# A change to a kernel

A Trainium2 kernel in raw Bass. Each change is traced through the code before it is run; then its result is given, and at the end why.

## The inputs

From the reference program:

~~~python
D_MODEL = 1024
BATCH = 1
SEQ = 1024
DEPTH = 1
ATT_HEADS = 8
ATT_KV_HEADS = 2
ATT_GROUP = ATT_HEADS // ATT_KV_HEADS
ATT_HEAD_DIM = 64
WINDOW = 128
ATT_BLOCK = 128
ROPE_THETA = 500000.0
ROPE_DIM = ATT_HEAD_DIM // 4
DN_HEADS = 4
DN_KEY_DIM = 128
DN_VAL_DIM = 128
DN_CONV = 4
DN_CHUNK = 64
ATT_Q_W = ATT_HEADS * ATT_HEAD_DIM
ATT_KV_W = ATT_KV_HEADS * ATT_HEAD_DIM
DN_QK_W = DN_HEADS * DN_KEY_DIM
DN_V_W = DN_HEADS * DN_VAL_DIM
DN_QKV_W = 2 * DN_QK_W + DN_V_W
MIX_W = ATT_Q_W + DN_V_W
IN_W = ATT_Q_W + 2 * ATT_KV_W + DN_QKV_W + DN_V_W + 2 * DN_HEADS
IN_SPLITS = (ATT_Q_W,
             ATT_Q_W + ATT_KV_W,
             ATT_Q_W + 2 * ATT_KV_W,
             ATT_Q_W + 2 * ATT_KV_W + DN_QKV_W,
             ATT_Q_W + 2 * ATT_KV_W + DN_QKV_W + DN_V_W,
             ATT_Q_W + 2 * ATT_KV_W + DN_QKV_W + DN_V_W + DN_HEADS)
PEER_HEADS = 8
PEER_KEYS = 128
PEER_EXPERTS = PEER_KEYS * PEER_KEYS
PEER_QDIM = 256
PEER_HALF = PEER_QDIM // 2
def setup_inputs(seed: int = 0):
    key = jax.random.key(seed)
    ks = jax.random.split(key, 17)
    f32 = jnp.float32
    def nrm(k, shape, scale):
        return jax.random.normal(k, shape, f32) * scale
    def gain(k, shape):
        return 1.0 + 0.02 * jax.random.normal(k, shape, f32)
    return {
        'x': nrm(ks[0], (BATCH, SEQ, D_MODEL), 1.0),
        'norm1_w': gain(ks[1], (DEPTH, D_MODEL)),
        'w_in': nrm(ks[2], (DEPTH, D_MODEL, IN_W), D_MODEL ** -0.5),
        'att_q_norm': gain(ks[3], (DEPTH, ATT_HEAD_DIM)),
        'att_k_norm': gain(ks[4], (DEPTH, ATT_HEAD_DIM)),
        'att_sinks': nrm(ks[5], (DEPTH, ATT_HEADS), 0.5),
        'dn_conv_w': nrm(ks[6], (DEPTH, DN_CONV, DN_QKV_W), DN_CONV ** -0.5),
        'dn_A_log': jnp.log(jax.random.uniform(ks[7], (DEPTH, DN_HEADS), f32, 1.0, 16.0)),
        'dn_dt_bias': 1.0 + 0.1 * jax.random.normal(ks[8], (DEPTH, DN_HEADS), f32),
        'dn_out_norm': gain(ks[9], (DEPTH, DN_VAL_DIM)),
        'w_out': nrm(ks[10], (DEPTH, MIX_W, D_MODEL), MIX_W ** -0.5),
        'norm2_w': gain(ks[11], (DEPTH, D_MODEL)),
        'peer_w_query': nrm(ks[12], (DEPTH, D_MODEL, PEER_HEADS * PEER_QDIM), D_MODEL ** -0.5),
        'peer_sub_keys1': nrm(ks[13], (DEPTH, PEER_KEYS, PEER_HALF), PEER_HALF ** -0.5),
        'peer_sub_keys2': nrm(ks[14], (DEPTH, PEER_KEYS, PEER_HALF), PEER_HALF ** -0.5),
        'peer_expert_down': nrm(ks[15], (DEPTH, PEER_EXPERTS, D_MODEL), D_MODEL ** -0.5),
        'peer_expert_up': nrm(ks[16], (DEPTH, PEER_EXPERTS, D_MODEL), PEER_HEADS ** -0.5),
    }
def setup_inputs(seed=0):
    import zlib
    import numpy as np
    out = dict(_drawn_inputs(seed))
    spreads = {}
    factors = {'att_q_norm': 6.416,
     'att_k_norm': 6.986,
     'att_sinks': 200.0,
     'dn_dt_bias': 37.891,
     'dn_out_norm': 9.298,
     'dn_A_log': 4.795,
     'norm2_w': 9.699}
    for name, (base, spread) in spreads.items():
        noise = np.random.default_rng([zlib.crc32(name.encode()), seed]).standard_normal(out[name].shape)
        drawn = base * np.exp(spread * noise) if base else spread * noise
        out[name] = jnp.asarray(drawn.astype(out[name].dtype))
    for name, factor in factors.items():
        out[name] = (out[name] * factor).astype(out[name].dtype)
    return out
~~~

## The kernel

This version passes the check below. Parts that the changes do not touch are left out, as marked.

~~~python
from contextlib import ExitStack
import numpy as np
import concourse.bass as bass
from concourse import mybir
F32 = mybir.dt.float32
U32 = mybir.dt.uint32
ALU = mybir.AluOpType
ACT = mybir.ActivationFunctionType
AX = mybir.AxisListType
P = 128
SEQ, D = 1024, 1024
TILES, KT = SEQ // P, D // P
AH, KVH, HD, ROPE = 8, 2, 64, 16
DH, DK, CONV = 4, 128, 4
QK_W = (AH + KVH) * HD
# ... lines 16 to 18 left out
IN_W = BETA0 + 2 * DH
CH = 512
N_IN, N_OUT, N_QRY = -(-IN_W // CH), D // CH, 4
CHUNKS = N_IN + N_OUT + N_QRY
PH, NKEY, TOPK = 8, 128, 16
SLOTS = PH * TOPK
EPS = 1e-6
LEVELS = 7
RING = 8
DOT_LEAD = 8
DIAG_LEAD = 4
HALF = SLOTS // 2
NW = 2
DIAGS = 16
NEG = -1e30
R_QK, R_DT, R_AL, R_SINK, R_DNW, R_N2 = 0, QK_W, QK_W + DH, QK_W + 2 * DH, QK_W + 2 * DH + AH, QK_W + 2 * DH + AH + DK
R_W = R_N2 + D
C_ID, C_ONE, C_TRI, C_LEV = 0, P, 2 * P, 3 * P
C_M0 = C_LEV + LEVELS * P
C_M1 = C_M0 + 2 * P
C_IOTA = C_M1 + 2 * P
C_EPS = C_IOTA + TOPK
# ... lines 41 to 47 stand in the diff
        self.sem, self.n = sem, n
    def upto(self, t, k):
        return t * self.n + k
def chunk_cols(c):
    return min(CH, IN_W - c * CH) if c < N_IN else CH
def build(nc, x_rope, weights, experts_down, experts_up, rows, cols, consts, out):
    with ExitStack() as ctx:
        def sb(name, shape, dt=F32):
            return ctx.enter_context(nc.sbuf_tensor(name, shape, dt))
        def sem(name):
            return ctx.enter_context(nc.semaphore(name))
        def steps(name, n):
            return Steps(sem(name), n)
# ... lines 61 to 67 left out
        hT = sb("hT", [P, KT, P])
        proj = sb("proj", [P, IN_W])
# ... lines 70 to 72 left out
        bufA = sb("bufA", [P, 2048])
        bufB = sb("bufB", [P, 2048])
        st = sb("st", [P, 96])
# ... lines 76 to 80 left out
        mix = sb("mix", [P, D])
        x2 = sb("x2", [P, D])
        h2 = sb("h2", [P, D])
        x2c = sb("x2c", [P, D])
# ... lines 85 to 91 stand in the diff
        gsum = sb("gsum", [P, 2, PH])
        idx = sb("idx", [P, SLOTS], U32)
        idxc = sb("idxc", [P, SLOTS], U32)
        idxu = sb("idxu", [P, SLOTS], U32)
        gatesc = sb("gatesc", [P, SLOTS])
        dots = sb("dots", [P, SLOTS])
        act_s = sb("act_s", [P, SLOTS])
        wgt = sb("wgt", [P, SLOTS])
        diag = sb("diag", [P, DIAGS, P])
        W = ctx.enter_context(nc.psum_tensor("W", [P, 6, 512], F32))
# ... lines 102 to 104 left out
        iota16 = cst[:, C_IOTA:C_IOTA + TOPK]
        eps = cst[:, C_EPS:C_EPS + 1]
        norm1 = col[:, K_N1:K_N1 + KT]
        convw = col[:, K_CONV:K_CONV + CONV * 12].rearrange("p (i b) -> p i b", i=CONV)
        keysT = col[:, K_KEYS:K_KEYS + 2 * NKEY].rearrange("p (s k) -> p s k", s=2)
# ... lines 110 to 120 left out
        qk = yflat[:, 0:QK_W]
        qk2 = yflat[:, QK_W:2 * QK_W].rearrange("p (n d) -> p n d", d=HD)
        rope_c = yflat[:, 2 * QK_W:2 * QK_W + 160].rearrange("p (n s e) -> p n s e", s=2, e=8)
        rope_s = ya[:, 0:2, 0:80].rearrange("p s (n e) -> p n s e", e=8)
        qs_s, ktok, o_sq = yb[:, 0:4, :], yb[:, 4:8, :], yb[:, 8:12, :]
        kd = ktok
        o_dn = ya[:, 0:4, :]
# ... lines 128 to 134 stand in the diff
        out_sb = mix
        def bank(b, n=4):
            return W[:, b, :].rearrange("p (n i) -> p n i", n=n)
        def flat(ap):
            return ap.rearrange("p a b -> p (a b)")
        def over_last(ap, n):
            return ap.unsqueeze(2).broadcast_to([P, ap.shape[1], n])
        def over_mid(ap, n):
            return ap.unsqueeze(1).broadcast_to([P, n, ap.shape[1]])
        consts_in = sem("consts_in")
        x_in = sem("x_in")
        w_in = [sem(f"w_in{i}") for i in range(NW)]
# ... lines 147 to 150 left out
        N1 = steps("norm1_step", 6)
        MM = steps("chunk_mm", CHUNKS)
        MV = steps("window_moved", 1)
        EV = steps("chunk_out", N_IN + N_QRY)
        AT = steps("att_step", 19)
        PT = steps("probs_t", 5)
        DN = steps("dn_step", 16)
        GT = steps("gate_step", 21)
        SG = steps("silu_gate", 1)
        CO = steps("core_step", 18)
        LV = steps("level_step", 4 * LEVELS)
        LM = steps("level_mask", LEVELS)
# ... lines 163 to 169 stand in the diff
        down_free = sem("down_free")
        gelu_done = sem("gelu_done")
        wgt_done = sem("wgt_done")
        diag_done = sem("diag_done")
        up_free = sem("up_free")
        out_ready = sem("out_ready")
        stored = sem("stored")
# ... lines 177 to 179 left out
        def interleaved(eng, segments, slots, lead=0, hand=lambda t: None, final=lambda u, t: None):
            assert len(segments) == len(SEG_SLOTS)
            for seg in segments:
                seg(0)
            hand(0)
            slots(0, 0, lead)
            final(None, 0)
            with eng.Fori(1, TILES) as t:
                k = lead
                for seg, n in zip(segments, SEG_SLOTS):
                    seg(t)
                    slots(t - 1, min(k, SLOTS), min(k + n, SLOTS))
                    k += n
                hand(t)
                slots(t, 0, lead)
                final(t - 1, t)
            slots(TILES - 1, lead, SLOTS)
            final(TILES - 1, None)
        @block.sync
        def _(sp):
# ... lines 200 to 218 stand in the diff
            for reg in (tile_no, late_no, down_no, up_no):
                pool.reg_mov(reg, DIAGS - RING if reg is up_no else 0)
            def wait_next(sem_, reg):
                pool.reg_add(reg, reg, 1)
                pool.wait_ge(consts_in, 48)
                pool.wait_ge(sem_, reg)
# ... lines 225 to 248 left out
        def _(pe):
            pe.wait_ge(consts_in, 48)
            pe.sem_inc(up_free, DIAGS)
            def chunk(t, c, dst, src):
                pe.wait_ge(w_in[c % NW], t * PER_W + 16 * (c // NW + 1))
                n = chunk_cols(c)
                wc = wring[:, c % NW, 0:KT * n].rearrange("p (k n) -> p k n", k=KT)
                for k in range(KT):
                    last = pe.matmul(dst[:, 0:n], src[:, k, :], wc[:, k, :], start=k == 0, stop=k == KT - 1)
                last.then_inc(MM.sem, 1)
            def transposes(dst, blocks):
                for j, b in enumerate(blocks):
                    last = pe.transpose(dst[:, j, :], b, ident)
# ... lines 262 to 280 stand in the diff
                    last = transposes(bank(2 + g), [proj[:, DN0 + P * b:DN0 + P * b + P]
                                                    for b in range(4 * g, 4 * g + 4)])
                last.then_inc(DN.sem, 1)
                pe.wait_ge(AT.sem, AT.upto(t, 8))
                transposes(bank(0), [flat(qk2[:, 2 * j:2 * j + 2, :]) for j in range(4)])
                pe.transpose(W[:, 1, 0:P], flat(qk2[:, AH:AH + KVH, :]), ident).then_inc(AT.sem, 1)
            def scores_seg(t):
                pe.wait_ge(AT.sem, AT.upto(t, 11))
# ... lines 289 to 294 left out
                last.then_inc(AT.sem, 1)
            def pv_seg(t):
                pe.wait_ge(AT.sem, AT.upto(t, 17))
# ... lines 298 to 309 left out
            def qk_norm_seg(t):
# ... lines 311 to 317 left out
            def decay_seg(t):
                pe.wait_ge(PT.sem, PT.upto(t, 5))
                pe.wait_ge(GT.sem, GT.upto(t, 14))
                pe.matmul(W[:, 0, 0:DH], tri, gs[:, 13, :], start=True, stop=True).then_inc(GT.sem, 1)
# ... lines 322 to 324 left out
            def core_a(t):
# ... lines 326 to 340 left out
            def level(m):
                def seg(t):
                    pe.wait_ge(LM.sem, LM.upto(t, m + 1))
                    if m:
                        pe.wait_ge(LV.sem, LV.upto(t, 4 * m))
                    else:
                        pe.wait_ge(CO.sem, CO.upto(t, 4))
                    for hh in range(DH):
                        last = pe.matmul(bank(2)[:, hh, :], lm[:, m % 2, hh, :], inv[:, hh, :], start=True, stop=True)
                    last.then_inc(LV.sem, 1)
                    pe.wait_ge(LV.sem, LV.upto(t, 4 * m + 2))
                    for hh in range(DH):
                        last = pe.matmul(bank(4)[:, hh, :], yy[:, hh, :], invT[:, hh, :], start=True, stop=True)
                    if m < LEVELS - 1:
                        for hh in range(DH):
                            last = pe.matmul(bank(3)[:, hh, :], invT[:, hh, :], yy[:, hh, :], start=True, stop=True)
                    last.then_inc(LV.sem, 1)
                return seg
            def core_b(t):
                pe.wait_ge(LV.sem, LV.upto(t, 4 * LEVELS))
# ... lines 361 to 367 left out
                    last = pe.matmul(bank(4)[:, hh, :], kd[:, hh, :], vn[:, hh, :], start=True, stop=True)
                last.then_inc(CO.sem, 1)
            def mix_seg(t):
# ... lines 371 to 405 stand in the diff
                if k0 == 0:
                    pe.wait_ge(handed_late, u + 1)
                for k in range(k0, k1):
                    pe.wait_ge(diag_done, u * SLOTS + k + 1)
                    pe.wait_ge(up_in[k % RING], u * PER_RING + 16 * (k // RING + 1))
                    for c in range(2):
                        last = pe.matmul(acc[:, c, :], diag[:, k % DIAGS, :],
                                         up_ring[:, k % RING, CH * c:CH * c + CH],
# ... lines 414 to 417 left out
        def _(act):
            act.wait_ge(consts_in, 48)
            act.activation(gs[:, 23, :], row[:, R_AL:R_AL + DH], ACT.Exp).then_inc(negA.sem, 1)
            def norm1_seg(t):
                if not isinstance(t, int):
                    act.wait_ge(idx_ready, t)
                act.wait_ge(x_in, t * 16 + 16)
                act.activation(h, xt[:, 0:D], ACT.Square, accum_out=st[:, 0:1]).then_inc(N1.sem, 1)
                act.wait_ge(N1.sem, N1.upto(t, 1))
                act.activation(st[:, 1:2], st[:, 0:1], ACT.Sqrt, bias=eps, scale=1.0 / D).then_inc(N1.sem, 1)
                act.wait_ge(N1.sem, N1.upto(t, 3))
                act.activation(h, xt[:, 0:D], ACT.Copy, scale=st[:, 2:3]).then_inc(N1.sem, 1)
# ... lines 430 to 446 stand in the diff
                    last = act.copy(cin[:, 4 * g:4 * g + 4, CONV - 1:], bank(2 + g))
                last.then_inc(DN.sem, 1)
                act.wait_ge(AT.sem, AT.upto(t, 9))
                act.copy(qT[:, :, :], bank(0)).then_inc(AT.sem, 1)
            def scores_seg(t):
                act.wait_ge(AT.sem, AT.upto(t, 16))
                for hh in range(AH):
                    act.activation(bufA[:, 256 * hh:256 * hh + 256], bufA[:, 256 * hh:256 * hh + 256], ACT.Exp,
                                   bias=st[:, 40 + hh:41 + hh], accum_out=st[:, 56 + hh:57 + hh])
                act.activation(st[:, 64:72], st[:, 48:56], ACT.Exp).then_inc(AT.sem, 1)
            def pv_seg(t):
# ... lines 458 to 461 left out
            def qk_norm_seg(t):
# ... lines 463 to 465 left out
                act.activation(yb[:, 0:8, :], ya[:, 0:8, :], ACT.Square).then_inc(DN.sem, 1)
                act.wait_ge(DN.sem, DN.upto(t, 12))
                act.activation(yb[:, 0:8, :], W[:, 2:4, :].rearrange("p b (n i) -> p (b n) i", n=4), ACT.Sqrt,
                               bias=eps).then_inc(DN.sem, 1)
# ... lines 470 to 472 left out
                act.copy(vtok, bank(5)).then_inc(SG.sem, 1)
            def decay_seg(t):
                act.wait_ge(GT.sem, GT.upto(t, 3))
                act.activation(gs[:, 3, :], gs[:, 2, :], ACT.Exp)
                act.activation(gs[:, 4, :], proj[:, BETA0:BETA0 + DH], ACT.Exp, scale=-1.0).then_inc(GT.sem, 1)
# ... lines 478 to 481 left out
                act.activation(gs[:, 17:20, :], gs[:, 14:17, :], ACT.Exp).then_inc(GT.sem, 1)
            def none(t):
                pass
            def level(m):
                def seg(t):
                    act.wait_ge(LV.sem, LV.upto(t, 4 * m + 1))
                    act.copy(yy[:, :, :], bank(2)).then_inc(LV.sem, 1)
                return seg
            def core_b(t):
                act.wait_ge(CO.sem, CO.upto(t, 7))
                act.copy(vn[:, :, :], bank(2)).then_inc(CO.sem, 1)
                act.wait_ge(CO.sem, CO.upto(t, 11))
                act.activation(o_sq, o_dn, ACT.Square).then_inc(CO.sem, 1)
                act.wait_ge(CO.sem, CO.upto(t, 13))
                act.activation(gs[:, 21, :], gs[:, 20, :], ACT.Sqrt, bias=eps, scale=1.0 / DK).then_inc(CO.sem, 1)
            def mix_seg(t):
                act.wait_ge(OU.sem, OU.upto(t, 1))
                for g in range(2):
                    last = act.copy(hT[:, 4 * g:4 * g + 4, :], bank(g))
                last.then_inc(OU.sem, 1)
            def norm2_seg(t):
                act.wait_ge(OU.sem, OU.upto(t, 3))
                act.activation(h, x2[:, :], ACT.Square, accum_out=st[:, 80:81]).then_inc(OU.sem, 1)
                act.wait_ge(OU.sem, OU.upto(t, 4))
                act.activation(st[:, 81:82], st[:, 80:81], ACT.Sqrt, bias=eps, scale=1.0 / D).then_inc(OU.sem, 1)
                act.wait_ge(OU.sem, OU.upto(t, 8))
# ... lines 508 to 526 stand in the diff
                    act.activation(act_s[:, k:k + 2], dots[:, k:k + 2], ACT.Gelu).then_inc(gelu_done, 1)
                    act.wait_ge(gelu_done, u * (SLOTS // 2) + k // 2 + 1)
                    for j in (k, k + 1):
                        act.activation(wgt[:, j:j + 1], act_s[:, j:j + 1], ACT.Copy,
                                       scale=gatesc[:, j:j + 1]).then_inc(wgt_done, 1)
                    act.wait_ge(wgt_done, u * SLOTS + k + 2)
                    for j in (k, k + 1):
# ... lines 534 to 547 stand in the diff
            def wait_before_max(stage, t, k):
                if isinstance(t, int):
                    dve.wait_ge(stage.sem, stage.upto(t, k))
                    return
                dve.reg_mul(level_reg, t, stage.n)
                dve.reg_add(level_reg, level_reg, k)
                dve.wait_ge(consts_in, 48)
                dve.wait_ge(stage.sem, level_reg)
# ... lines 556 to 559 left out
            dve.wait_ge(consts_in, 48)
            dve.wait_ge(negA.sem, 1)
            dve.tensor_scalar(gs[:, 22, :], gs[:, 23, :], -1.0, None, ALU.mult).then_inc(negA.sem, 1)
            dve.wait_ge(negA.sem, 2)
            dve.wait_ge(cleared, 4)
            def norm1_seg(t):
                dve.wait_ge(N1.sem, N1.upto(t, 2))
                dve.reciprocal(st[:, 2:3], st[:, 1:2]).then_inc(N1.sem, 1)
                dve.wait_ge(N1.sem, N1.upto(t, 5))
# ... lines 569 to 571 left out
                last.then_inc(N1.sem, 1)
            def none(t):
                pass
            def qk_seg(t):
                dve.wait_ge(AT.sem, AT.upto(t, 1))
                dve.tensor_reduce(st[:, 10:20], h[:, 0:QK_W].rearrange("p (n d) -> p n d", d=HD), AX.X,
                                  ALU.add).then_inc(AT.sem, 1)
                dve.wait_ge(AT.sem, AT.upto(t, 3))
                dve.reciprocal(st[:, 30:40], st[:, 20:30]).then_inc(AT.sem, 1)
                dve.wait_ge(AT.sem, AT.upto(t, 4))
                qk3 = qk.rearrange("p (n d) -> p n d", d=HD)
                dve.tensor_tensor(qk3, proj[:, 0:QK_W].rearrange("p (n d) -> p n d", d=HD),
                                  over_last(st[:, 30:40], HD), ALU.mult).then_inc(AT.sem, 1)
                dve.wait_ge(AT.sem, AT.upto(t, 5))
# ... lines 586 to 612 left out
            def softmax_seg(t):
# ... lines 614 to 632 left out
            def conv_seg(t):
# ... lines 634 to 652 left out
            def qk_norm_seg(t):
# ... lines 654 to 659 left out
            def decay_seg(t):
# ... lines 661 to 706 left out
            def core_a(t):
# ... lines 708 to 714 left out
                dve.tensor_tensor(lt, lt, bank(1), ALU.mult).then_inc(CO.sem, 1)
# ... lines 716 to 722 left out
                dve.tensor_tensor(rr, vb, ks_s, ALU.subtract).then_inc(CO.sem, 1)
                dve.tensor_tensor(kd, ktok, over_last(gs[:, 17, :], P), ALU.mult)
            def level(m):
                def seg(t):
                    if m < LEVELS - 1:
                        masked(t, m + 1).then_inc(LM.sem, 1)
                    dve.wait_ge(LV.sem, LV.upto(t, 4 * m + 3))
                    if m < LEVELS - 1:
                        dve.tensor_tensor(inv, inv, bank(3), ALU.subtract)
                    dve.tensor_tensor(invT, invT, bank(4), ALU.subtract).then_inc(LV.sem, 1)
                return seg
            def core_b(t):
                dve.wait_ge(CO.sem, CO.upto(t, 9))
                dve.tensor_tensor(o_dn, qs_s, bank(3), ALU.add)
                dve.tensor_tensor(state[:, :, :], state[:, :, :], over_last(gs[:, 18, :], P),
                                  ALU.mult).then_inc(CO.sem, 1)
                dve.wait_ge(CO.sem, CO.upto(t, 10))
                dve.tensor_tensor(state[:, :, :], state[:, :, :], bank(4), ALU.add).then_inc(CO.sem, 1)
                dve.wait_ge(CO.sem, CO.upto(t, 12))
                dve.tensor_reduce(gs[:, 20, :], o_sq, AX.X, ALU.add).then_inc(CO.sem, 1)
                dve.wait_ge(CO.sem, CO.upto(t, 14))
                dve.reciprocal(gs[:, 20, :], gs[:, 21, :]).then_inc(CO.sem, 1)
                dve.wait_ge(CO.sem, CO.upto(t, 15))
                dve.tensor_tensor(o_dn, o_dn, over_last(gs[:, 20, :], P), ALU.mult).then_inc(CO.sem, 1)
                dve.wait_ge(CO.sem, CO.upto(t, 16))
                dve.tensor_tensor(o_dn, o_dn, over_mid(dn_w, DH), ALU.mult).then_inc(CO.sem, 1)
                dve.wait_ge(CO.sem, CO.upto(t, 17))
                dve.tensor_tensor(mix[:, 512:D], flat(o_dn), proj[:, GATE0:BETA0], ALU.mult).then_inc(CO.sem, 1)
            def out_seg(t):
                dve.wait_ge(MM.sem, MM.upto(t, N_IN + N_OUT))
                dve.tensor_tensor(x2[:, :], xt[:, 0:D], flat(W[:, 2:4, :]), ALU.add).then_inc(OU.sem, 1)
            def norm2_seg(t):
                dve.wait_ge(OU.sem, OU.upto(t, 5))
                dve.reciprocal(st[:, 82:83], st[:, 81:82]).then_inc(OU.sem, 1)
                dve.wait_ge(OU.sem, OU.upto(t, 6))
# ... lines 758 to 846 stand in the diff
                    down = down_ring[:, k % RING, :]
                    dve.tensor_tensor_reduce(out=down, in0=down, in1=h2c[:, :], scale=1.0, scalar=0.0,
                                             op0=ALU.mult, op1=ALU.add, accum_out=dots[:, k:k + 1]).then_inc(down_free, 1)
            def hand(t):
                if not isinstance(t, int):
                    dve.wait_ge(down_free, t * SLOTS + RING)
                    dve.wait_ge(wgt_done, t * SLOTS)
                dve.wait_ge(idx_ready, t + 1)
                dve.tensor_copy(idxc[:, :], idx[:, :])
                dve.tensor_copy(idxu[:, 0:HALF], idx[:, 0:HALF])
                dve.tensor_copy(gatesc[:, :], flat(gates[:, :, :]))
                dve.tensor_copy(h2c[:, :], h2[:, :]).then_inc(handed, 1)
                dve.wait_ge(handed, t + 1)
# ... lines 860 to 865 stand in the diff
                    dve.tensor_copy(idxu[:, HALF:SLOTS], idx[:, HALF:SLOTS])
                    dve.tensor_copy(x2c[:, :], x2[:, :]).then_inc(handed_late, 1)
            dve.sem_inc(down_free, RING)
            interleaved(dve, segments, slots, DOT_LEAD, hand, final)
def kernel(x, norm1_w, w_in, att_q_norm, att_k_norm, att_sinks, dn_conv_w, dn_A_log, dn_dt_bias, dn_out_norm,
# ... lines 871 to 884 left out
    def chunks(w):
        out_ = np.zeros((-(-w.shape[1] // CH), P, KT * CH), np.float32)
        for c in range(out_.shape[0]):
            part = w[:, c * CH:(c + 1) * CH]
# ... lines 889 to 911 left out
~~~

## The check

Each version is built for the chip and then run in the instruction-level simulator with its race detector on. The run must end, and the outputs must be finite and agree with the reference within bounds. A version can fail by a data race, a semaphore race, a deadlock, NaN or inf, wrong values, a read of memory that it has not written, or a refusal by the build. The simulator fills memory that was never written with NaN and refuses most reads of bytes that still belong to an earlier tile. The race detector takes semaphore waits and drains, with what follows from them, as order. Queue order serves between TensorE's matmuls and transposes, except in the row-tile case below; on another engine it does not order a compute instruction's write after an earlier compute instruction's read, whatever the distance. It also counts as data races, when nothing orders them, two engines on one PSUM bank and 32-partition quadrant, reads included; two matmuls from different row tiles of one tiling mode into one bank and quadrant; and two Pool instructions in which different Q7 cores both read or both write the same 16 partitions, the cores being counted from each operand's start partition. A wait on an engine's compute instruction covers its earlier compute instructions. Most reads of SBUF or PSUM bytes last written under another tensor's name are refused, padding included.

## Change 1, to the kernel above

~~~diff
--- before.py
+++ after.py
@@ -41,7 +41,8 @@
 C_W = C_EPS + 1
 K_N1, K_CONV, K_KEYS = 0, KT, KT + CONV * 12
 K_W = K_KEYS + 2 * NKEY
-SEG_SLOTS = [4, 6, 6, 4, 6, 4, 4, 4, 4] + [4] * LEVELS + [4, 4, 6, 2, 8, 6, 4, 4, 4, 4, 12]
+SEG_SLOTS = ([4, 2] + [4] * N_IN + [4, 6, 4, 4, 6, 4] + [2] * LEVELS + [4, 4, 2, 4, 4]
+             + [4] * N_QRY + [4, 8, 8, 2])
 assert sum(SEG_SLOTS) == SLOTS and all(n % 2 == 0 for n in SEG_SLOTS)
 class Steps:
     def __init__(self, sem, n):
@@ -85,7 +86,7 @@
         h2c = sb("h2c", [P, D])
         v16 = sb("v16", [P, 2 * PH, TOPK])
         i16 = sb("i16", [P, 2 * PH, TOPK], U32)
-        top = sb("top", [P, PH, TOPK])
+        top_s = sb("top_s", [P, PH, TOPK])
         sel = sb("sel", [P, PH, TOPK], U32)
         sab = sb("sab", [P, 2, SLOTS], U32)
         gates = sb("gates", [P, PH, TOPK])
@@ -128,7 +129,6 @@
         dec = proj[:, 0:512].rearrange("p (h i) -> p h i", h=DH)
         lm = proj[:, DN0:DN0 + 1024].rearrange("p (n h i) -> p n h i", n=2, h=DH)
         intra = proj[:, DN0 + 1024:DN0 + 1536].rearrange("p (h i) -> p h i", h=DH)
-        sc2 = proj[:, 0:2048].rearrange("p (n k) -> p n k", k=NKEY)
         sabf = mix[:, 0:256].rearrange("p (s m) -> p s m", s=2)
         pick = mix[:, 256:512].rearrange("p (s m) -> p s m", s=2)
         i16f = mix[:, 512:768].rearrange("p (n k) -> p n k", k=TOPK)
@@ -163,7 +163,8 @@
         OU = steps("out_step", 9)
         QT = steps("query_t", 2 * N_QRY)
         SC = steps("key_scores", N_QRY)
-        TK = steps("topk_step", 20)
+        TK = steps("topk_step", 15 * N_QRY)
+        SM = steps("gate_softmax", 4)
         idx_ready = sem("idx_ready")
         handed = sem("handed")
         handed_late = sem("handed_late")
@@ -200,19 +201,45 @@
             sp.dma_start(cst[:, :], consts).then_inc(consts_in, 16)
             sp.dma_start(row[:, :], rows.broadcast_to([P, R_W])).then_inc(consts_in, 16)
             sp.dma_start(col[:, :], cols).then_inc(consts_in, 16)
-            def loads(t):
-                tok = slice(0, P) if isinstance(t, int) else bass.ds(t * P, P)
-                if not isinstance(t, int):
-                    sp.wait_ge(OU.sem, OU.upto(t - 1, 3))
+            counted = sp.alloc_register("counted")
+            def wait_apart(sem_, t, n, k):
+                if isinstance(t, int):
+                    sp.wait_ge(sem_, t * n + k)
+                    return
+                sp.reg_mul(counted, t, n)
+                sp.reg_add(counted, counted, k)
+                sp.wait_ge(consts_in, 48)
+                sp.wait_ge(sem_, counted)
+            def load_x(t):
+                tok = slice(t * P, t * P + P) if isinstance(t, int) else bass.ds(t * P, P)
                 sp.dma_start(xt[:, :], x_rope[tok, :]).then_inc(x_in, 16)
-                for c in range(CHUNKS):
-                    if not (isinstance(t, int) and c < NW):
+            def load_chunks(t, chunks, first=False):
+                for c in chunks:
+                    if not first:
                         sp.wait_ge(MM.sem, MM.upto(t, c - NW + 1))
                     n = chunk_cols(c)
                     sp.dma_start(wring[:, c % NW, 0:KT * n], weights[c, :, 0:KT * n]).then_inc(w_in[c % NW], 16)
-            loads(0)
-            with sp.Fori(1, TILES) as t:
-                loads(t)
+            def next_tile(t):
+                wait_apart(OU.sem, t, OU.n, 3)
+                load_x(t + 1)
+                load_chunks(t + 1, range(NW))
+            def store_before(t):
+                u = t - 1
+                tok = slice(u * P, u * P + P) if isinstance(u, int) else bass.ds(u * P, P)
+                wait_apart(out_ready, t, 1, 0)
+                sp.dma_start(out[tok, :], out_sb[:, :]).then_inc(stored, 16)
+                wait_apart(stored, t, 16, 0)
+            load_x(0)
+            load_chunks(0, range(NW), first=True)
+            load_chunks(0, range(NW, CHUNKS))
+            next_tile(0)
+            with sp.Fori(1, TILES - 1) as t:
+                load_chunks(t, range(NW, CHUNKS))
+                next_tile(t)
+                store_before(t)
+            load_chunks(TILES - 1, range(NW, CHUNKS))
+            store_before(TILES - 1)
+            store_before(TILES)
         @block.gpsimd
         def _(pool):
             tile_no, late_no, down_no, up_no = (pool.alloc_register(n) for n in ("tile_no", "late_no", "down_no", "up_no"))
@@ -262,19 +289,18 @@
                 return last
             def norm1_seg(t):
                 if not isinstance(t, int):
-                    pe.wait_ge(TK.sem, TK.upto(t - 1, 4))
+                    pe.wait_ge(idx_ready, t)
                 pe.wait_ge(N1.sem, N1.upto(t, 4))
                 transposes(bank(0), [h[:, P * j:P * j + P] for j in range(4)])
                 transposes(bank(1), [h[:, P * j:P * j + P] for j in range(4, 8)]).then_inc(N1.sem, 1)
-            def proj_a(t):
-                pe.wait_ge(N1.sem, N1.upto(t, 6))
-                for c in range(3):
-                    chunk(t, c, W[:, 2 + c, :], hT)
-            def proj_b(t):
-                for c in range(3, N_IN):
+            def project(c):
+                def seg(t):
+                    if c == 0:
+                        pe.wait_ge(N1.sem, N1.upto(t, 6))
                     if c >= 4:
                         pe.wait_ge(EV.sem, EV.upto(t, c - 3))
                     chunk(t, c, W[:, 2 + c % 4, :], hT)
+                return seg
             def transpose_seg(t):
                 pe.wait_ge(EV.sem, EV.upto(t, N_IN))
                 for g in range(3):
@@ -371,35 +397,40 @@
                 pe.wait_ge(CO.sem, CO.upto(t, 18))
                 transposes(bank(0), [mix[:, P * j:P * j + P] for j in range(4)])
                 transposes(bank(1), [mix[:, P * j:P * j + P] for j in range(4, 8)]).then_inc(OU.sem, 1)
-            def out_seg(t):
-                pe.wait_ge(OU.sem, OU.upto(t, 2))
-                for c in range(2):
+            def project_out(c):
+                def seg(t):
+                    pe.wait_ge(OU.sem, OU.upto(t, 2))
                     chunk(t, N_IN + c, W[:, 2 + c, :], hT)
+                return seg
             def norm2_seg(t):
                 pe.wait_ge(OU.sem, OU.upto(t, 7))
                 transposes(bank(0), [h2[:, P * j:P * j + P] for j in range(4)])
                 transposes(bank(1), [h2[:, P * j:P * j + P] for j in range(4, 8)]).then_inc(OU.sem, 1)
-            def query_mm(t):
-                pe.wait_ge(OU.sem, OU.upto(t, 9))
-                for c in range(N_QRY):
-                    chunk(t, N_IN + N_OUT + c, W[:, 2 + c, :], hT)
-            def key_seg(t):
-                for c in range(N_QRY):
-                    pe.wait_ge(EV.sem, EV.upto(t, N_IN + c + 1))
-                    if c >= 2:
-                        pe.wait_ge(QT.sem, QT.upto(t, 2 * c - 2))
-                    transposes(bank(c % 2), [bufA[:, CH * c + P * j:CH * c + P * j + P]
-                                             for j in range(4)]).then_inc(QT.sem, 1)
-                    pe.wait_ge(QT.sem, QT.upto(t, 2 * c + 2))
-                    for j in range(4):
-                        last = pe.matmul(W[:, 2 + c, P * j:P * j + P], bufB[:, CH * c + P * j:CH * c + P * j + P],
-                                         keysT[:, j % 2, :], start=True, stop=True)
-                    last.then_inc(SC.sem, 1)
+            def query(c):
+                def seg(t):
+                    if c < N_QRY:
+                        pe.wait_ge(OU.sem, OU.upto(t, 9))
+                        chunk(t, N_IN + N_OUT + c, W[:, 2 + c, :], hT)
+                    if c > 0:
+                        keys(t, c - 1)
+                return seg
+            def keys(t, c):
+                pe.wait_ge(EV.sem, EV.upto(t, N_IN + c + 1))
+                if c >= 2:
+                    pe.wait_ge(QT.sem, QT.upto(t, 2 * c - 2))
+                transposes(bank(c % 2), [bufA[:, CH * c + P * j:CH * c + P * j + P]
+                                         for j in range(4)]).then_inc(QT.sem, 1)
+                pe.wait_ge(QT.sem, QT.upto(t, 2 * c + 2))
+                for j in range(4):
+                    last = pe.matmul(W[:, 2 + c, P * j:P * j + P], bufB[:, CH * c + P * j:CH * c + P * j + P],
+                                     keysT[:, j % 2, :], start=True, stop=True)
+                last.then_inc(SC.sem, 1)
             def none(t):
                 pass
-            segments = [norm1_seg, proj_a, proj_b, transpose_seg, scores_seg, pv_seg, qk_norm_seg, decay_seg,
-                        core_a] + [level(m) for m in range(LEVELS)] + [
-                        core_b, mix_seg, out_seg, norm2_seg, query_mm, key_seg, none, none, none, none, none]
+            segments = [none, norm1_seg] + [project(c) for c in range(N_IN)] + [
+                transpose_seg, scores_seg, pv_seg, qk_norm_seg, decay_seg, core_a] + [
+                level(m) for m in range(LEVELS)] + [core_b, mix_seg, project_out(0), project_out(1), norm2_seg] + [
+                query(c) for c in range(N_QRY + 1)] + [none, none, none]
             def slots(u, k0, k1):
                 if k0 == k1:
                     return
@@ -430,17 +461,18 @@
             def copy_chunk(t, c, dst, src):
                 act.wait_ge(MM.sem, MM.upto(t, c + 1))
                 act.copy(dst, src).then_inc(EV.sem, 1)
-            def proj_a(t):
-                for c in range(2):
-                    copy_chunk(t, c, proj[:, CH * c:CH * c + CH], W[:, 2 + c, :])
-            def proj_b(t):
-                act.wait_ge(EV.sem, EV.upto(t, 2))
-                act.activation(h[:, 0:QK_W], proj[:, 0:QK_W], ACT.Square).then_inc(AT.sem, 1)
-                act.wait_ge(AT.sem, AT.upto(t, 2))
-                act.activation(st[:, 20:30], st[:, 10:20], ACT.Sqrt, bias=eps, scale=1.0 / HD).then_inc(AT.sem, 1)
-                for c in range(2, N_IN):
+            def project(c):
+                def seg(t):
+                    if c == 2:
+                        act.wait_ge(EV.sem, EV.upto(t, 2))
+                        act.activation(h[:, 0:QK_W], proj[:, 0:QK_W], ACT.Square).then_inc(AT.sem, 1)
+                    if c == 3:
+                        act.wait_ge(AT.sem, AT.upto(t, 2))
+                        act.activation(st[:, 20:30], st[:, 10:20], ACT.Sqrt, bias=eps,
+                                       scale=1.0 / HD).then_inc(AT.sem, 1)
                     n = chunk_cols(c)
                     copy_chunk(t, c, proj[:, CH * c:CH * c + n], W[:, 2 + c % 4, 0:n])
+                return seg
             def transpose_seg(t):
                 act.wait_ge(DN.sem, DN.upto(t, 2))
                 for g in range(3):
@@ -508,19 +540,21 @@
                 for g in range(2):
                     last = act.copy(hT[:, 4 * g:4 * g + 4, :], bank(g))
                 last.then_inc(OU.sem, 1)
-            def query_out(t):
-                for c in range(N_QRY):
-                    copy_chunk(t, N_IN + N_OUT + c, bufA[:, CH * c:CH * c + CH], W[:, 2 + c, :])
-            def key_seg(t):
-                for c in range(N_QRY):
-                    act.wait_ge(QT.sem, QT.upto(t, 2 * c + 1))
-                    act.copy(bufB[:, CH * c:CH * c + CH], W[:, c % 2, :]).then_inc(QT.sem, 1)
+            def query(c):
+                def seg(t):
+                    if c < N_QRY:
+                        copy_chunk(t, N_IN + N_OUT + c, bufA[:, CH * c:CH * c + CH], W[:, 2 + c, :])
+                    if c > 0:
+                        act.wait_ge(QT.sem, QT.upto(t, 2 * c - 1))
+                        act.copy(bufB[:, CH * c - CH:CH * c], W[:, (c - 1) % 2, :]).then_inc(QT.sem, 1)
+                return seg
             def gate_exp(t):
-                act.wait_ge(TK.sem, TK.upto(t, 10))
-                act.activation(gates[:, :, :], gates[:, :, :], ACT.Exp).then_inc(TK.sem, 1)
-            segments = [norm1_seg, proj_a, proj_b, transpose_seg, scores_seg, pv_seg, qk_norm_seg, decay_seg,
-                        none] + [level(m) for m in range(LEVELS)] + [
-                        core_b, mix_seg, none, norm2_seg, query_out, key_seg, none, none, gate_exp, none, none]
+                act.wait_ge(SM.sem, SM.upto(t, 1))
+                act.activation(gates[:, :, :], gates[:, :, :], ACT.Exp).then_inc(SM.sem, 1)
+            segments = [none, norm1_seg] + [project(c) for c in range(N_IN)] + [
+                transpose_seg, scores_seg, pv_seg, qk_norm_seg, decay_seg, none] + [
+                level(m) for m in range(LEVELS)] + [core_b, mix_seg, none, none, norm2_seg] + [
+                query(c) for c in range(N_QRY + 1)] + [none, gate_exp, none]
             def slots(u, k0, k1):
                 for k in range(k0, k1, 2):
                     act.wait_ge(down_free, u * SLOTS + RING + k + 2)
@@ -534,14 +568,7 @@
                         act.wait_ge(up_free, u * SLOTS + j + 1)
                         act.activation(diag[:, j % DIAGS, :], ident, ACT.Copy,
                                        scale=wgt[:, j:j + 1]).then_inc(diag_done, 1)
-            def finish(u, t):
-                if u is None:
-                    return
-                tok = slice(u * P, u * P + P) if isinstance(u, int) else bass.ds(u * P, P)
-                act.wait_ge(out_ready, u + 1)
-                act.dma_start(out[tok, :], out_sb[:, :]).then_inc(stored, 16)
-                act.wait_ge(stored, u * 16 + 16)
-            interleaved(act, segments, slots, DIAG_LEAD, final=finish)
+            interleaved(act, segments, slots, DIAG_LEAD)
         @block.vector
         def _(dve):
             level_reg = dve.alloc_register("level_reg")
@@ -758,89 +785,100 @@
                 dve.scalar_tensor_tensor(out=h2[:, :], in0=x2[:, :], scalar=st[:, 82:83], in1=norm2,
                                          op0=ALU.mult, op1=ALU.mult).then_inc(OU.sem, 1)
             s_in = flat(W[:, 2:6, :]).rearrange("p (n k) -> p n k", k=NKEY)
-            def top_a(t):
-                for n in range(2 * PH):
-                    if n % 4 == 0:
-                        wait_before_max(SC, t, n // 4 + 1)
-                    last = dve.max(v16[:, n, 0:8], s_in[:, n, :])
-                last.then_inc(TK.sem, 1)
-                wait_before_max(TK, t, 1)
-                for n in range(2 * PH):
-                    last = dve.match_replace(sc2[:, n, :], v16[:, n, 0:8], s_in[:, n, :], -3e38)
-                last.then_inc(TK.sem, 1)
-            def top_b(t):
-                wait_before_max(TK, t, 2)
-                for n in range(2 * PH):
-                    last = dve.max(v16[:, n, 8:16], sc2[:, n, :])
-                last.then_inc(TK.sem, 1)
-                for n in range(2 * PH):
-                    last = dve.max_index(i16[:, n, 0:8], v16[:, n, 0:8], s_in[:, n, :])
-                last.then_inc(TK.sem, 1)
-                wait_before_max(TK, t, 3)
-                for n in range(2 * PH):
-                    last = dve.max_index(i16[:, n, 8:16], v16[:, n, 8:16], sc2[:, n, :])
-                last.then_inc(TK.sem, 1)
-            cand = bufA[:, :].rearrange("p (n a b) -> p n a b", a=TOPK, b=TOPK)
-            cand2 = bufA[:, :].rearrange("p (n c) -> p n c", n=PH)
-            left = proj[:, 0:2048].rearrange("p (n c) -> p n c", n=PH)
-            v_h = v16[:, :, :].rearrange("p (n s) k -> p n s k", s=2)
-            def top_c(t):
-                dve.wait_ge(TK.sem, TK.upto(t, 5))
-                for n in range(PH):
-                    last = dve.tensor_tensor(cand[:, n], over_last(v_h[:, n, 0, :], TOPK),
-                                             over_mid(v_h[:, n, 1, :], TOPK), ALU.add)
-                last.then_inc(TK.sem, 1)
-                wait_before_max(TK, t, 6)
-                for n in range(PH):
-                    last = dve.max(top[:, n, 0:8], cand2[:, n, :])
-                last.then_inc(TK.sem, 1)
-                wait_before_max(TK, t, 7)
-                for n in range(PH):
-                    last = dve.match_replace(left[:, n, :], top[:, n, 0:8], cand2[:, n, :], -3e38)
-                last.then_inc(TK.sem, 1)
-            def top_d(t):
-                wait_before_max(TK, t, 8)
-                for n in range(PH):
-                    last = dve.max(top[:, n, 8:16], left[:, n, :])
-                last.then_inc(TK.sem, 1)
-                dve.wait_ge(TK.sem, TK.upto(t, 9))
-                dve.tensor_tensor(gates[:, :, :], top[:, :, :], over_last(top[:, :, 0], TOPK),
-                                  ALU.subtract).then_inc(TK.sem, 1)
-                for n in range(PH):
-                    dve.max_index(sel[:, n, 0:8], top[:, n, 0:8], cand2[:, n, :])
-                for n in range(PH):
-                    dve.max_index(sel[:, n, 8:16], top[:, n, 8:16], left[:, n, :])
-                dve.wait_ge(TK.sem, TK.upto(t, 11))
-                dve.tensor_reduce(gsum[:, 0, :], gates[:, :, :], AX.X, ALU.add).then_inc(TK.sem, 1)
-                dve.wait_ge(TK.sem, TK.upto(t, 12))
-                dve.reciprocal(gsum[:, 1, :], gsum[:, 0, :])
-                dve.tensor_scalar(sab[:, 0, :], flat(sel[:, :, :]), 4, None, ALU.logical_shift_right)
-                dve.tensor_scalar(sab[:, 1, :], flat(sel[:, :, :]), TOPK - 1, None, ALU.bitwise_and).then_inc(TK.sem, 1)
-            def top_e(t):
-                dve.wait_ge(TK.sem, TK.upto(t, 13))
-                dve.tensor_tensor(gates[:, :, :], gates[:, :, :], over_last(gsum[:, 1, :], TOPK), ALU.mult)
-                dve.tensor_copy(sabf[:, :, :], sab[:, :, :])
-                dve.tensor_copy(i16f[:, :, :], i16[:, :, :]).then_inc(TK.sem, 1)
-                i_h = i16f[:, :, :].rearrange("p (n s) k -> p n s k", s=2)
-                own = bufB[:, :].rearrange("p (m k) -> p m k", k=TOPK)
-                for s in range(2):
-                    dve.wait_ge(TK.sem, TK.upto(t, 14 + 3 * s))
-                    dve.tensor_tensor(own, over_last(sabf[:, s, :], TOPK), over_mid(iota16, SLOTS),
-                                      ALU.is_equal).then_inc(TK.sem, 1)
-                    dve.wait_ge(TK.sem, TK.upto(t, 15 + 3 * s))
-                    for n in range(PH):
-                        last = dve.tensor_tensor(own[:, TOPK * n:TOPK * n + TOPK, :], own[:, TOPK * n:TOPK * n + TOPK, :],
-                                                 over_mid(i_h[:, n, s, :], TOPK), ALU.mult)
-                    last.then_inc(TK.sem, 1)
-                    dve.wait_ge(TK.sem, TK.upto(t, 16 + 3 * s))
-                    last = dve.tensor_reduce(pick[:, s, :], own, AX.X, ALU.add)
-                    last.then_inc(TK.sem, 1)
-                dve.wait_ge(TK.sem, TK.upto(t, 20))
-                dve.scalar_tensor_tensor(out=idx[:, :], in0=pick[:, 0, :], scalar=float(NKEY), in1=pick[:, 1, :],
-                                         op0=ALU.mult, op1=ALU.add).then_inc(idx_ready, 1)
-            segments = [norm1_seg, none, qk_seg, transpose_seg, softmax_seg, conv_seg, qk_norm_seg, decay_seg,
-                        core_a] + [level(m) for m in range(LEVELS)] + [
-                        core_b, none, out_seg, norm2_seg, none, none, top_a, top_b, lambda t: (top_c(t), top_d(t)), top_e, none]
+            def top(c):
+                items, heads = range(4 * c, 4 * c + 4), range(2 * c, 2 * c + 2)
+                sc2 = proj[:, 0:512].rearrange("p (n k) -> p n k", n=4)
+                left = proj[:, 512:1024].rearrange("p (n k) -> p n k", n=2)
+                own = proj[:, 1024:2048].rearrange("p (s m k) -> p s m k", s=2, k=TOPK)
+                cand = bufA[:, CH * c:CH * c + CH].rearrange("p (n a b) -> p n a b", a=TOPK, b=TOPK)
+                sums = bufA[:, CH * c:CH * c + CH].rearrange("p (n k) -> p n k", n=2)
+                mine = slice(2 * TOPK * c, 2 * TOPK * c + 2 * TOPK)
+                v_h = v16[:, 4 * c:4 * c + 4, :].rearrange("p (n s) k -> p n s k", s=2)
+                i_h = i16f[:, 4 * c:4 * c + 4, :].rearrange("p (n s) k -> p n s k", s=2)
+                def seg(t):
+                    def after(k):
+                        wait_before_max(TK, t, 15 * c + k)
+                    wait_before_max(SC, t, c + 1)
+                    for n in items:
+                        last = dve.max(v16[:, n, 0:8], s_in[:, n, :])
+                    last.then_inc(TK.sem, 1)
+                    after(1)
+                    for j, n in enumerate(items):
+                        last = dve.match_replace(sc2[:, j, :], v16[:, n, 0:8], s_in[:, n, :], -3e38)
+                    last.then_inc(TK.sem, 1)
+                    after(2)
+                    for j, n in enumerate(items):
+                        last = dve.max(v16[:, n, 8:16], sc2[:, j, :])
+                    last.then_inc(TK.sem, 1)
+                    for n in items:
+                        dve.max_index(i16[:, n, 0:8], v16[:, n, 0:8], s_in[:, n, :])
+                    after(3)
+                    for j, n in enumerate(items):
+                        last = dve.max_index(i16[:, n, 8:16], v16[:, n, 8:16], sc2[:, j, :])
+                    last.then_inc(TK.sem, 1)
+                    for j in range(2):
+                        last = dve.tensor_tensor(cand[:, j], over_last(v_h[:, j, 0, :], TOPK),
+                                                 over_mid(v_h[:, j, 1, :], TOPK), ALU.add)
+                    last.then_inc(TK.sem, 1)
+                    after(5)
+                    for j, n in enumerate(heads):
+                        last = dve.max(top_s[:, n, 0:8], sums[:, j, :])
+                    last.then_inc(TK.sem, 1)
+                    after(6)
+                    for j, n in enumerate(heads):
+                        last = dve.match_replace(left[:, j, :], top_s[:, n, 0:8], sums[:, j, :], -3e38)
+                    last.then_inc(TK.sem, 1)
+                    after(7)
+                    for j, n in enumerate(heads):
+                        last = dve.max(top_s[:, n, 8:16], left[:, j, :])
+                    last.then_inc(TK.sem, 1)
+                    for j, n in enumerate(heads):
+                        dve.max_index(sel[:, n, 0:8], top_s[:, n, 0:8], sums[:, j, :])
+                    after(8)
+                    for j, n in enumerate(heads):
+                        last = dve.max_index(sel[:, n, 8:16], top_s[:, n, 8:16], left[:, j, :])
+                    last.then_inc(TK.sem, 1)
+                    dve.wait_ge(TK.sem, TK.upto(t, 15 * c + 9))
+                    dve.tensor_scalar(sab[:, 0, mine], flat(sel[:, 2 * c:2 * c + 2, :]), 4, None,
+                                      ALU.logical_shift_right)
+                    dve.tensor_scalar(sab[:, 1, mine], flat(sel[:, 2 * c:2 * c + 2, :]), TOPK - 1, None,
+                                      ALU.bitwise_and).then_inc(TK.sem, 1)
+                    dve.wait_ge(TK.sem, TK.upto(t, 15 * c + 10))
+                    dve.tensor_copy(sabf[:, :, mine], sab[:, :, mine])
+                    dve.tensor_copy(i16f[:, 4 * c:4 * c + 4, :], i16[:, 4 * c:4 * c + 4, :]).then_inc(TK.sem, 1)
+                    dve.wait_ge(TK.sem, TK.upto(t, 15 * c + 11))
+                    for s_ in range(2):
+                        last = dve.tensor_tensor(own[:, s_], over_last(sabf[:, s_, mine], TOPK),
+                                                 over_mid(iota16, 2 * TOPK), ALU.is_equal)
+                    last.then_inc(TK.sem, 1)
+                    dve.wait_ge(TK.sem, TK.upto(t, 15 * c + 12))
+                    for s_ in range(2):
+                        for j in range(2):
+                            part = own[:, s_, TOPK * j:TOPK * j + TOPK, :]
+                            last = dve.tensor_tensor(part, part, over_mid(i_h[:, j, s_, :], TOPK), ALU.mult)
+                    last.then_inc(TK.sem, 1)
+                    dve.wait_ge(TK.sem, TK.upto(t, 15 * c + 13))
+                    for s_ in range(2):
+                        last = dve.tensor_reduce(pick[:, s_, mine], own[:, s_], AX.X, ALU.add)
+                    last.then_inc(TK.sem, 1)
+                    dve.wait_ge(TK.sem, TK.upto(t, 15 * c + 14))
+                    dve.scalar_tensor_tensor(out=idx[:, mine], in0=pick[:, 0, mine], scalar=float(NKEY),
+                                             in1=pick[:, 1, mine], op0=ALU.mult, op1=ALU.add).then_inc(TK.sem, 1)
+                return seg
+            def gate_seg(t):
+                dve.tensor_tensor(gates[:, :, :], top_s[:, :, :], over_last(top_s[:, :, 0], TOPK),
+                                  ALU.subtract).then_inc(SM.sem, 1)
+                dve.wait_ge(SM.sem, SM.upto(t, 2))
+                dve.tensor_reduce(gsum[:, 0, :], gates[:, :, :], AX.X, ALU.add).then_inc(SM.sem, 1)
+                dve.wait_ge(SM.sem, SM.upto(t, 3))
+                dve.reciprocal(gsum[:, 1, :], gsum[:, 0, :]).then_inc(SM.sem, 1)
+                dve.wait_ge(SM.sem, SM.upto(t, 4))
+                dve.tensor_tensor(gates[:, :, :], gates[:, :, :], over_last(gsum[:, 1, :], TOPK),
+                                  ALU.mult).then_inc(idx_ready, 1)
+            segments = [none, norm1_seg, none, none, none, qk_seg, none, none,
+                        transpose_seg, softmax_seg, conv_seg, qk_norm_seg, decay_seg, core_a] + [
+                level(m) for m in range(LEVELS)] + [core_b, none, none, out_seg, norm2_seg] + [
+                none, none] + [top(c) for c in range(N_QRY)] + [gate_seg, none]
             def slots(u, k0, k1):
                 for k in range(k0, k1):
                     dve.wait_ge(down_in[k % RING], u * PER_RING + 16 * (k // RING + 1))
@@ -860,6 +898,8 @@
             def final(u, t):
                 if u is not None:
                     dve.wait_ge(up_free, u * SLOTS + DIAGS + SLOTS)
+                    if t is None:
+                        dve.wait_ge(stored, 16 * u)
                     dve.tensor_tensor(out_sb[:, :], x2c[:, :], flat(acc[:, :, :]), ALU.add).then_inc(out_ready, 1)
                     dve.wait_ge(out_ready, u + 1)
                 if t is not None:
~~~

### Trace

1. The hunks, in order.
 - `SEG_SLOTS` gets a new list. `top` is renamed `top_s`. The 2048-wide `sc2` view goes. `TK` becomes 15*N_QRY steps, and `SM` (4 steps) is new.
 - Sync: x and chunks 0 and 1 of the next tile are prefetched. The output store moves here from ACT, using `out_ready`, `stored` and the register `counted`.
 - PE: norm1 waits on `idx_ready`. The projections, `project_out`, `query` and `keys` become one segment per chunk (banks 0 to 5).
 - ACT: `project`, `query` and `gate_exp` follow, and its store is removed.
 - DVE: `top(c)` handles one query chunk over `proj`, `bufA`, `mix` and `idx`. `gate_seg` is new, and `final` gains a wait on `stored`.

2. Slot sum. IN_W = 512+256+1536+512+8 = 2824, so N_IN = 6. The sum is 6 + 24 + 28 + 14 + 18 + 16 + 22 = 128, as the assert asks. The list has 2+6+6+7+5+4+4 = 34 entries.
 PE has 2+6+6+7+5+5+3 = 34, ACT the same, and DVE 8+6+7+5+8 = 34. All lists match.

3. Segment alignment, for deadlock.
 - ACT's `project(2)` is index 4 and increments AT to 1. DVE's `qk_seg` is index 5, waits AT 1 and gives AT 2. ACT's `project(3)`, index 5, takes AT 2 and gives AT 3 before its slots.
 - PE's `query(1)`, index 27, raises SC to 1; DVE's `top(0)` is index 28. PE's `query(4)`, index 30, gives SC 4; `top(3)` is index 31.
 - `gate_seg` and `gate_exp` are both index 32.
 - Slots: DVE leads by 8, ACT by 4, PE by 0. ACT's diag of slot j needs PE done with j-16; a group of at most 8 with lead 4 stays inside 16. The Pool loop is left out, and its printed inputs do not change. No cycle appears.

4. Prefetch. `next_tile(t)` waits OU 3 of tile t, which is the `x2` add, the last reader of `xt` on DVE. ACT's norm1 read and the rope reads precede it in the chain.
 Chunk 0 of tile t+1 waits `MM.upto(t+1, -1)`; for t = 0 that is 11, so chunk 10, the last user of ring slot 0, is done. Chunk 1 waits 12, so chunk 11 is done.
 Loop t = 1..6 loads tiles 2 to 7, and the tail loads the rest of tile 7. `w_in` counts stay at six per slot per tile.

5. Is `out_sb`, which is `mix`, still safe without ACT's wait on the store? `store_before(t)` waits `out_ready` >= t, stores tile t-1 and waits `stored` >= 16t. Only then does the next trip load chunk 2 of tile t+1.
 The attention and core writes of `mix` in tile t+1 need the transposes, and PE's `transpose_seg` waits `EV.upto(t, N_IN)`. That needs MM of chunk 2 and so `w_in` from a DMA issued after the store's wait. The order is transitive.
 - Middle: `final(1, 2)` writes `out_sb` in tile 2; the store of tile 0 finished before tile 2's chunk 2.
 - Last: `final(7, None)` has no later projection behind it. It waits `stored` >= 112, which is seven stores, tiles 0 to 6. `store_before(7)` provides the seventh and needs only `out_ready` 7; `store_before(8)` then waits 8 and finally 128. There is no cycle and no race.

6. Does the store order block the pipeline? In trip t, sync reaches `store_before(t)` with all chunks of tile t issued. `final(t-1, t)` needs `up_free` of tile t-1 and tile t's segments, nothing of tile t+1. It can complete.

7. Projection banks. `project(c)` for c = 4, 5 waits EV 1 and 2: banks 2 and 3 have been copied. Banks 2 to 5 of the previous tile were last read by DVE's `s_in` reads. PE's norm1 waits `idx_ready` >= t, the last increment of `gate_seg`, which covers them.
 ACT's overwrite of `proj`, where `sc2`, `left` and `own` lived, waits `idx_ready` in norm1 as well.

8. Keys. `keys(0)`: EV 7, transposes to bank 0, QT 1, ACT copies bank 0 to `bufB`, QT 2, matmuls to bank 2 after ACT's copy of bank 2, SC 1.
 `keys(1)` uses bank 1 and `keys(2)` waits QT 2 before bank 0. PE may write banks 3 to 5 while DVE reads bank 2, and ACT touches banks 0, 1 and its own chunk bank. The Trainium skill's PSUM page says different banks run clean.

9. `top(c)` counts: max 1, replace 2, max 3, index 4, cand 5, max 6, replace 7, max 8, index 9, `sab` 10, copies 11, equal 12, mult 13, reduce 14, `idx` 15. That is 15 per chunk and 60 per tile; `15 * c + k` agrees throughout.
 - cand reads `v16` after the wait for 3. It overwrites bufA chunk c, read by PE's transposes, which SC c+1 covers; ACT is writing other chunks.
 - The first `max_index` needs only step 1.
 - The second chunk rewrites `sc2`, `left` and `own`: their last reads are steps 4, 9 and 14, and the wait for 14 precedes chunk c+1.
 The Trainium skill's Vector page says the DRAIN does not protect same-engine reads after writes. Each dependent pair here has a wait, not just issue order.

10. Shapes and first reads. `own` is 2*32*16 = 1024 columns. `over_last` of 32 gives [P, 32, 16]; `part` is [P, 16, 16]. `sabf` and `i16f` slices are written by step 11 before the reads after its wait. `mine` for c = 3 is 96 to 127. `left` and `own` lie in `proj` columns 512 to 2047. The gate columns start at 2304 and were consumed at CO 18.

11. Does an early write of `idx` meet a reader? `idx` is read by the copies in `hand` and `final`. The next tile's DVE waits on N1 steps that follow its own N1 3 increment, later than those copies, so they are covered before `top(0)`.

12. `gate_seg`. Its first instruction has no wait of its own. It reads `top_s`, finished at step 8, and step 9 onward waited for that. `gates` was last read by `hand`, which waited on `handed`.
 SM runs 1 DVE, 2 ACT, 3 and 4 DVE, each waited for. `idx_ready` follows the `idx` write on the same queue, so a wait on it covers `idx`.

13. Weighing. Counts, banks and buffer reuse all close on printed lines. What remains are left-out lines, mainly the Pool loop and the `h` view. The riskiest new access is the DMA read of `out_sb` on sync against later writes of `mix`. It is closed by `wait_apart(stored, t, 16, 0)` ahead of the next chunk loads, and by `dve.wait_ge(stored, 16 * u)` in the last `final`. The forecast is a pass.

Verdict before the run: it passes the check (chance of passing: 84 in 100).

### Result

The version passed the check.

## Why change 1 passed

A near version failed with a data race:

~~~text
RaceCondition: Single-core race (core 0)
WRITE(mix) without proper synchronization with prior op READ(mix) that updates stored to 112, but this WRITE only waited on stored >= 96. The prior op is SDMA packets on HWDGE queue of SP (qSPDynamicHW) engines 0,1,2,3,4,5,6,7,8,9,10,11,12,13,14,15 (#113 on engine 0).
Prior Instruction I-193 :  SP DMACopy wait:S[out_ready]>=7 out=[dt.float32@out_set+786432:[[1024, 128], [1, 1024]]] in=[dt.float32@mix_set:[[1024, 128], [1, 1024]]] queue=qSPDynamicHW mode=Copy oob_is_err=True cce_op=AluOpType.bypass single_packet=False ant_dge_precooked=True  update:S[stored]+=16
[cut]
~~~

From that version to this one:

~~~diff
--- before.py
+++ after.py
@@ -212,5 +212,5 @@
                 sp.wait_ge(sem_, counted)
             def load_x(t):
-                tok = slice(0, P) if isinstance(t, int) else bass.ds(t * P, P)
+                tok = slice(t * P, t * P + P) if isinstance(t, int) else bass.ds(t * P, P)
                 sp.dma_start(xt[:, :], x_rope[tok, :]).then_inc(x_in, 16)
             def load_chunks(t, chunks, first=False):
@@ -229,5 +229,5 @@
                 wait_apart(out_ready, t, 1, 0)
                 sp.dma_start(out[tok, :], out_sb[:, :]).then_inc(stored, 16)
-                sp.wait_ge(stored, u * 16 + 16)
+                wait_apart(stored, t, 16, 0)
             load_x(0)
             load_chunks(0, range(NW), first=True)
@@ -899,4 +899,6 @@
                 if u is not None:
                     dve.wait_ge(up_free, u * SLOTS + DIAGS + SLOTS)
+                    if t is None:
+                        dve.wait_ge(stored, 16 * u)
                     dve.tensor_tensor(out_sb[:, :], x2c[:, :], flat(acc[:, :, :]), ALU.add).then_inc(out_ready, 1)
                     dve.wait_ge(out_ready, u + 1)
~~~

The easiest break was the reuse of `mix`, also named `out_sb`, after the store moved from ACT to sync. In earlier tiles, `store_before(t)` waits `stored` >= 16t before the next chunk loads. Later DVE work needs those chunks, so a new `mix` write follows the store's read.

After tile 7's projections no further chunk load carries that order. `store_before(7)` stores tile 6 and takes `stored` from 96 to 112. `final(7, None)` then overwrites `out_sb`, and its `up_free` wait says nothing about sync's DMA.

This version adds `if t is None: dve.wait_ge(stored, 16 * u)`, with u = 7, hence 112. The near version lacks those two lines. Its message names this pair: the store waiting `out_ready` >= 7 and updating `stored` to 112, against a `mix` write known only to follow 96. That 96 is `store_before(6)`, inherited through tile 7's loads.

The kernel before the change was protected by ACT's `act.wait_ge(stored, u * 16 + 16)`, ahead of the last tile's remaining diagonals, on which `up_free` depends.

The deciding rule is in the message: here, DVE's write of `mix` must follow the count that the earlier reading DMA brings, by its own wait or through work issued after such a wait. The Trainium skill's DMA page agrees that only the full increment shows a DMA has finished.

The trace in hindsight. Step 5 decided it: it counted seven stores, 7 x 16 = 112, and stated the wait in the last `final` that the near version lacks (step 13 quotes it). Step 4 rested partly on left-out lines for the rope reads and `PER_W`, step 5 for the attention write of `mix`, and step 3 left the Pool loop unprinted. The simulator's pass settles those doubts for the checker; a run on a chip is not run.

To carry over. When a DMA store moves to another queue, check every later write of its source buffer, above all the last one after the loop, for a wait on that store's full count, either direct or through work issued after such a wait.
